# Start-up of the first layer: pacing of the first weight loads, and the split of the normalised activations between ScalarE and VectorE

A Trainium2 kernel in raw Bass, reviewed for correctness before it was run.

## The reference

~~~python
import jax, jax.numpy as jnp
from jax import lax
import numpy as np
D_MODEL = 1024
BATCH = 1
SEQ = 256
DEPTH = 2
N_BRANCH = 4
MIX_W = 256
SGU_GROUPS = 4
SGU_CHUNK = 128
N_Q_HEADS = 4
N_KV_HEADS = 2
HEAD_DIM = 64
WINDOW = 128
ROT_DIM = HEAD_DIM // 4
ROPE_THETA = 500000.0
SHORT_CONV = 3
CONFORMER_CONV = 31
N_GROUPS = 4
EXPERTS_PER_GROUP = 4
N_EXPERTS = N_GROUPS * EXPERTS_PER_GROUP
TOP_K = 2
D_EXPERT = 256
EPS = 1e-6
IN_WIDTHS = (MIX_W, MIX_W,
             N_Q_HEADS * HEAD_DIM, N_KV_HEADS * HEAD_DIM, N_KV_HEADS * HEAD_DIM,
             MIX_W, MIX_W, MIX_W,
             MIX_W, MIX_W)
D_IN = sum(IN_WIDTHS)
kernel_name = 'hybrid_gated_branches_hier_moe'
def rmsnorm(x, g):
    xf = x.astype(jnp.float32)
    y = xf * lax.rsqrt(jnp.mean(xf * xf, axis=-1, keepdims=True) + EPS)
    return (y * g.astype(jnp.float32)).astype(x.dtype)
def layernorm(x, g, b):
    xf = x.astype(jnp.float32)
    mu = jnp.mean(xf, axis=-1, keepdims=True)
    xc = xf - mu
    var = jnp.mean(xc * xc, axis=-1, keepdims=True)
    y = xc * lax.rsqrt(var + EPS) * g.astype(jnp.float32) + b.astype(jnp.float32)
    return y.astype(x.dtype)
def causal_dwconv(x, w):
    k, c = w.shape
    return lax.conv_general_dilated(x, w[:, None, :], window_strides=(1,), padding=[(k - 1, 0)],
                                    dimension_numbers=('NWC', 'WIO', 'NWC'), feature_group_count=c)
def split_cols(p):
    outs, start = [], 0
    for w in IN_WIDTHS:
        outs.append(p[..., start:start + w])
        start += w
    return outs
def rope_tables(positions):
    inv = ROPE_THETA ** (-jnp.arange(0, ROT_DIM, 2, dtype=jnp.float32) / ROT_DIM)
    ang = positions.astype(jnp.float32)[..., None] * inv
    return jnp.cos(ang)[:, :, None, :], jnp.sin(ang)[:, :, None, :]
def apply_partial_rope(x, cos, sin):
    half = ROT_DIM // 2
    x1 = x[..., :half].astype(jnp.float32)
    x2 = x[..., half:ROT_DIM].astype(jnp.float32)
    rot = jnp.concatenate([x1 * cos - x2 * sin, x2 * cos + x1 * sin], axis=-1).astype(x.dtype)
    return jnp.concatenate([rot, x[..., ROT_DIM:]], axis=-1)
def sgu_mixer(u, v, ln_g, ln_b, w_s, b_s):
    bsz, s, _ = u.shape
    nc = s // SGU_CHUNK
    u = jax.nn.gelu(u)
    v = layernorm(jax.nn.gelu(v), ln_g, ln_b)
    vc = v.reshape(bsz, nc, SGU_CHUNK, SGU_GROUPS, MIX_W // SGU_GROUPS)
    causal = jnp.tril(jnp.ones((SGU_CHUNK, SGU_CHUNK), dtype=bool))
    w = jnp.where(causal[None], w_s, 0)
    z = jnp.einsum('gts,bnsgc->bntgc', w, vc) + b_s.T[None, None, :, :, None]
    return u * z.reshape(bsz, s, MIX_W)
def swa_sink_attention(q, k, v, qn_g, kn_g, sinks, cos, sin):
    bsz, s, _ = q.shape
    nb = s // WINDOW
    grp = N_Q_HEADS // N_KV_HEADS
    q = apply_partial_rope(rmsnorm(q.reshape(bsz, s, N_Q_HEADS, HEAD_DIM), qn_g), cos, sin)
    k = apply_partial_rope(rmsnorm(k.reshape(bsz, s, N_KV_HEADS, HEAD_DIM), kn_g), cos, sin)
    v = v.reshape(bsz, s, N_KV_HEADS, HEAD_DIM)
    qb = q.reshape(bsz, nb, WINDOW, N_KV_HEADS, grp, HEAD_DIM)
    def band(t):
        tb = t.reshape(bsz, nb, WINDOW, N_KV_HEADS, HEAD_DIM)
        prev = jnp.pad(tb, ((0, 0), (1, 0), (0, 0), (0, 0), (0, 0)))[:, :-1]
        return jnp.concatenate([prev, tb], axis=2)
    kb, vb = band(k), band(v)
    sc = jnp.einsum('bnqhgd,bnkhd->bnhgqk', qb, kb, preferred_element_type=jnp.float32) * (HEAD_DIM ** -0.5)
    qi = jnp.arange(WINDOW)[:, None]
    ki = jnp.arange(2 * WINDOW)[None, :]
    diff = qi + WINDOW - ki
    in_win = (diff >= 0) & (diff < WINDOW)
    first = (jnp.arange(nb) == 0)[:, None, None]
    valid = in_win[None] & ~(first & (ki < WINDOW)[None])
    sc = jnp.where(valid[None, :, None, None], sc, -jnp.inf)
    sink = sinks.astype(jnp.float32).reshape(N_KV_HEADS, grp)[None, None, :, :, None, None]
    m = jnp.maximum(jnp.max(sc, axis=-1, keepdims=True), sink)
    p = jnp.exp(sc - m)
    p = p / (jnp.sum(p, axis=-1, keepdims=True) + jnp.exp(sink - m))
    o = jnp.einsum('bnhgqk,bnkhd->bnqhgd', p.astype(vb.dtype), vb)
    return o.reshape(bsz, s, N_Q_HEADS * HEAD_DIM)
def short_conv_mixer(b_gate, c_gate, xin, w3):
    return c_gate * causal_dwconv(b_gate * xin, w3)
def conformer_conv(a, gate, w31, b31, cn_g, cn_b):
    y = a * jax.nn.sigmoid(gate)
    y = causal_dwconv(y, w31) + b31
    return jax.nn.silu(layernorm(y, cn_g, cn_b))
def mixing_block(h, cos, sin, w_in, sgu_ln_g, sgu_ln_b, sgu_w, sgu_b, q_norm_g, k_norm_g, sinks,
                 conv3_w, conv31_w, conv31_b, cnorm_g, cnorm_b, w_branch, w_gate, b_gate, w_o):
    bsz, s, _ = h.shape
    a_u, a_v, b_q, b_k, b_v, c_b, c_c, c_x, d_a, d_g = split_cols(h @ w_in)
    y_a = sgu_mixer(a_u, a_v, sgu_ln_g, sgu_ln_b, sgu_w, sgu_b)
    y_b = swa_sink_attention(b_q, b_k, b_v, q_norm_g, k_norm_g, sinks, cos, sin)
    y_c = short_conv_mixer(c_b, c_c, c_x, conv3_w)
    y_d = conformer_conv(d_a, d_g, conv31_w, conv31_b, cnorm_g, cnorm_b)
    ys = jnp.stack([y_a, y_b, y_c, y_d], axis=2)
    gates = jax.nn.sigmoid(h @ w_gate + b_gate).reshape(bsz, s, N_BRANCH, D_MODEL)
    merged = jnp.einsum('bsnc,ncd,bsnd->bsd', ys, w_branch, gates)
    return merged @ w_o
def hier_moe(h, w_group, b_group, w_expert, b_expert, w_e_gate, w_e_up, w_e_down):
    bsz, s, d = h.shape
    t = h.reshape(-1, d)
    g_logits = (t @ w_group + b_group).astype(jnp.float32)
    g_idx = jnp.argmax(g_logits, axis=-1)
    g_w = jnp.take_along_axis(jax.nn.softmax(g_logits, axis=-1), g_idx[:, None], axis=-1)
    e_logits = (t @ w_expert + b_expert).astype(jnp.float32).reshape(-1, N_GROUPS, EXPERTS_PER_GROUP)
    e_in = jnp.take_along_axis(e_logits, g_idx[:, None, None], axis=1)[:, 0]
    top_v, top_i = lax.top_k(e_in, TOP_K)
    top_w = jax.nn.softmax(top_v, axis=-1) * g_w
    expert_id = g_idx[:, None] * EXPERTS_PER_GROUP + top_i
    combine = jnp.sum(jax.nn.one_hot(expert_id, N_EXPERTS, dtype=jnp.float32) * top_w[..., None], axis=1)
    hid = jax.nn.silu(jnp.einsum('td,edf->tef', t, w_e_gate)) * jnp.einsum('td,edf->tef', t, w_e_up)
    out = jnp.einsum('tef,efd,te->td', hid, w_e_down, combine.astype(t.dtype))
    return out.reshape(bsz, s, d)
def setup_inputs(seed: int = 0) -> dict:
    key = jax.random.key(seed)
    ks = jax.random.split(key, 32)
    L = DEPTH
    f32 = jnp.float32
    def nrm(k, shape, scale):
        return jax.random.normal(k, shape, dtype=f32) * scale
    def gain(k, shape):
        return 1.0 + nrm(k, shape, 0.02)
    return {
        'x': nrm(ks[0], (BATCH, SEQ, D_MODEL), 1.0),
        'positions': jnp.broadcast_to(jnp.arange(SEQ, dtype=jnp.int32)[None], (BATCH, SEQ)),
        'norm1_g': gain(ks[1], (L, D_MODEL)),
        'w_in': nrm(ks[2], (L, D_MODEL, D_IN), D_MODEL ** -0.5),
        'sgu_ln_g': gain(ks[3], (L, MIX_W)),
        'sgu_ln_b': nrm(ks[4], (L, MIX_W), 0.02),
        'sgu_w': nrm(ks[5], (L, SGU_GROUPS, SGU_CHUNK, SGU_CHUNK), SGU_CHUNK ** -0.5),
        'sgu_b': gain(ks[6], (L, SGU_GROUPS, SGU_CHUNK)),
        'q_norm_g': gain(ks[7], (L, HEAD_DIM)),
        'k_norm_g': gain(ks[8], (L, HEAD_DIM)),
        'sinks': nrm(ks[9], (L, N_Q_HEADS), 0.5),
        'conv3_w': nrm(ks[10], (L, SHORT_CONV, MIX_W), SHORT_CONV ** -0.5),
        'conv31_w': nrm(ks[11], (L, CONFORMER_CONV, MIX_W), CONFORMER_CONV ** -0.5),
        'conv31_b': nrm(ks[12], (L, MIX_W), 0.02),
        'cnorm_g': gain(ks[13], (L, MIX_W)),
        'cnorm_b': nrm(ks[14], (L, MIX_W), 0.02),
        'w_branch': nrm(ks[15], (L, N_BRANCH, MIX_W, D_MODEL), MIX_W ** -0.5),
        'w_gate': nrm(ks[16], (L, D_MODEL, N_BRANCH * D_MODEL), D_MODEL ** -0.5),
        'b_gate': nrm(ks[17], (L, N_BRANCH * D_MODEL), 0.02),
        'w_o': nrm(ks[18], (L, D_MODEL, D_MODEL), D_MODEL ** -0.5),
        'norm2_g': gain(ks[19], (L, D_MODEL)),
        'w_group': nrm(ks[20], (L, D_MODEL, N_GROUPS), D_MODEL ** -0.5),
        'b_group': nrm(ks[21], (L, N_GROUPS), 0.01),
        'w_expert': nrm(ks[22], (L, D_MODEL, N_EXPERTS), D_MODEL ** -0.5),
        'b_expert': nrm(ks[23], (L, N_EXPERTS), 0.01),
        'w_e_gate': nrm(ks[24], (L, N_EXPERTS, D_MODEL, D_EXPERT), D_MODEL ** -0.5),
        'w_e_up': nrm(ks[25], (L, N_EXPERTS, D_MODEL, D_EXPERT), D_MODEL ** -0.5),
        'w_e_down': nrm(ks[26], (L, N_EXPERTS, D_EXPERT, D_MODEL), D_EXPERT ** -0.5),
    }
def reference(x, positions, norm1_g, w_in, sgu_ln_g, sgu_ln_b, sgu_w, sgu_b, q_norm_g, k_norm_g, sinks,
              conv3_w, conv31_w, conv31_b, cnorm_g, cnorm_b, w_branch, w_gate, b_gate, w_o,
              norm2_g, w_group, b_group, w_expert, b_expert, w_e_gate, w_e_up, w_e_down):
    cos, sin = rope_tables(positions)
    for l in range(DEPTH):
        h = rmsnorm(x, norm1_g[l])
        x = x + mixing_block(h, cos, sin, w_in[l], sgu_ln_g[l], sgu_ln_b[l], sgu_w[l], sgu_b[l],
                             q_norm_g[l], k_norm_g[l], sinks[l], conv3_w[l], conv31_w[l], conv31_b[l],
                             cnorm_g[l], cnorm_b[l], w_branch[l], w_gate[l], b_gate[l], w_o[l])
        h = rmsnorm(x, norm2_g[l])
        x = x + hier_moe(h, w_group[l], b_group[l], w_expert[l], b_expert[l],
                         w_e_gate[l], w_e_up[l], w_e_down[l])
    return x
_drawn_inputs = setup_inputs
def setup_inputs(seed=0):
    import zlib
    import numpy as np
    out = dict(_drawn_inputs(seed))
    spreads = {}
    factors = {'sgu_ln_g': 20.708,
     'sgu_ln_b': 13.836,
     'q_norm_g': 4.017,
     'k_norm_g': 6.623,
     'sinks': 69.518,
     'cnorm_g': 12.097,
     'cnorm_b': 12.986,
     'b_gate': 3.25,
     'b_group': 90.123,
     'b_expert': 20.924,
     'sgu_b': 5.951,
     'norm2_g': 3.518}
    for name, (base, spread) in spreads.items():
        noise = np.random.default_rng([zlib.crc32(name.encode()), seed]).standard_normal(out[name].shape)
        drawn = base * np.exp(spread * noise) if base else spread * noise
        out[name] = __import__('jax').numpy.asarray(drawn.astype(out[name].dtype))
    for name, factor in factors.items():
        out[name] = (out[name] * factor).astype(out[name].dtype)
    return out
~~~

## The kernel before

This version passed the check below.

Parts that the change does not touch are left out, as marked.

~~~python
from contextlib import ExitStack
import numpy as np
import concourse.bass as bass
from concourse import mybir
F32 = mybir.dt.float32
F32R = mybir.dt.float32r
I32 = mybir.dt.int32
ALU = mybir.AluOpType
ACT = mybir.ActivationFunctionType
AX = mybir.AxisListType.X
P = 128
EPS = 1e-6
ROPE_THETA = 500000.0
NEG = -1.0e30
RAW = 4
RAW_M = 6
PART = 4
UNIT = 2048
DMAS = 2
def trunk(nc, x_in, positions, norm1_g, w_in, sgu_ln_g, sgu_ln_b, sgu_w, sgu_b, q_norm_g, k_norm_g, sinks,
          conv3_w, conv31_w, conv31_b, cnorm_g, cnorm_b, w_branch, w_gate, b_gate, w_o,
          norm2_g, w_group, b_group, w_expert, b_expert, w_e_gate, w_e_up, w_e_down, out):
    DEPTH, D, D_IN = w_in.shape
    SEQ = x_in.shape[1]
    T = SEQ // P
    KT = D // P
    NBR, MIX = w_branch.shape[1], w_branch.shape[2]
    CT = MIX // P
    GS = sgu_w.shape[1]
    HD = q_norm_g.shape[1]
    NQ = sinks.shape[1]
    NKV = (D_IN - 7 * MIX - NQ * HD) // (2 * HD)
    NH = NQ + NKV
    ROT = HD // 4
    HALF = ROT // 2
    K3, K31 = conv3_w.shape[1], conv31_w.shape[1]
    NG = w_group.shape[2]
    NE = w_expert.shape[2]
    EPG = NE // NG
    F = w_e_gate.shape[3]
    FT = F // P
    NR = NG + NE
    assert (T, KT, CT, GS, NQ, NG, EPG, FT) == (2, 8, 2, 4, 4, 4, 4, 2) and SEQ == 256
    units_a = [("in", b, h) for b in range(4) for h in range(2)] + [("in_last", 4, h) for h in range(2)]
    GB = [0, 2, 4, 6, 1, 3, 5, 7]
# ... lines 46 to 52 left out
    PART_H = (0, 1, 2, 3, 1, 2)
    NA, NM = len(units_a), len(units_m)
    SKIP = NM - len(units_h)
    assert all(n % r == 0 for n, r in ((NA, RAW), (NA, PART), (NM, RAW_M), (NM, PART)))
    G0, O0 = 10, 32
    GQ = [n for n, u in enumerate(units_a) if u[0] == "gate_q"]
    YU = [n for n, u in enumerate(units_a) if u[0] == "branch"]
    AHEAD = PART - 1
# ... lines 61 to 63 left out
    class At:
# ... lines 65 to 78 left out
        def free(self, n, first):
            deep = RAW if self.moe and first and n < RAW or not self.moe and (n >= RAW or self.l == 0) else RAW_M
            return self.unit(n) + 1 + RAW - deep
        def landed(self, n):
            layers = (self.l + 1 if self.raw(n) < RAW else 0) if self.moe else self.l
            ring = RAW_M if self.moe else RAW
            whole = NM // RAW_M if self.half else 1
            return 16 * DMAS * (layers * (NA // RAW) + self.passes * (NM // RAW_M) + n // ring + whole)
    with ExitStack() as ctx:
        def sb(name, shape, dt=F32):
            return ctx.enter_context(nc.sbuf_tensor(name, shape, dt))
        def raw_at(slot):
            return raw[:, slot, :] if slot < RAW else mid[:, (slot - RAW) * UNIT:(slot - RAW + 1) * UNIT]
        def sem(name):
            return ctx.enter_context(nc.semaphore(name))
# ... lines 94 to 123 left out
        NROW = K31 + 3 + K3
        rows = sb("rows", [NROW, MIX])
        BR = NBR * KT
# ... lines 127 to 181 left out
        tab = sb("tab", [P, 3, 10], I32)
        h_hi = a_hi[:, :].rearrange("p (k s) -> p k s", k=KT)
        h_lo = a_lo[:, :].rearrange("p (k s) -> p k s", k=KT)
        g_hi = y_lo[:, 2:4, :].rearrange("p a s -> p (a s)").rearrange("p (k s) -> p k s", k=KT)
# ... lines 186 to 217 left out
        Y_BANKS = ((4, 5), (6, 7), (4, 5), (6, 7), (1, 2), (3, 0), (4, 5), (6, 7))
        Y_AFTER = {2: 0, 3: 1, 6: 2, 7: 3}
        O_BANKS = ((1, 2), (3, 0))
        X_BANKS = ((6, 7), (4, 5))
        GT_BANKS = (6, 7, 2, 3, 0, 4, 5, 1)
        small_bank, cw_bank = 1, 2
        LG, RANK, COUNT, POSB = (0, 32), (64, 72), 80, 256
        bank = [ctx.enter_context(nc.psum_tensor(f"bank{i}", [P, 512], F32)) for i in range(8)]
        landed = [sem(f"landed{i}") for i in range(RAW_M)]
        hi_done = sem("hi_done")
        split_done = sem("split_done")
        unit_used = sem("unit_used")
        x_loaded, pos_loaded = [sem(f"x_loaded{t}") for t in range(T)], sem("pos_loaded")
        par_g = sem("par_g")
        par_a, par_r = sem("par_a"), sem("par_r")
        pool_consts = sem("pool_consts")
# ... lines 234 to 240 left out
        MAXP = NG + 3
        DVE_STEPS = 165
# ... lines 243 to 260 left out
        def _(sp):
            for t in range(T):
                sp.dma_start(x[:, t, :], x_in[0, P * t:P * t + P, :]).then_inc(x_loaded[t], 16)
            def norm_gains(l):
                sp.dma_start(g1[:, :], norm1_g[l].rearrange("(p c) -> p c", c=KT)).then_inc(par_g, 16)
            def mixer_parameters(l):
                sp.dma_start(lng[:, :], row(sgu_ln_g, l)).then_inc(par_a, 16)
# ... lines 268 to 288 left out
            def load_half(at, l, e0):
                for n, (kind, i, h) in enumerate(units_h):
# ... lines 291 to 293 left out
                    for j in range(2):
                        for q in range(2):
# ... lines 296 to 300 left out
                            else:
                                d = dst[:, o:o + 512]
                                s = w_e_down[l, e0 + i, P * j:P * j + P, 512 * q:512 * q + 512]
                            sp.dma_start(d, s).then_inc(landed[slot], 16)
            def load(at, n, kind, i, h, l, e=None, first=False):
                slot = at.raw(n)
                if first and RAW <= n < RAW_M:
                    sp.wait_ge(S("y_lo_done"), 4 * (l + 1))
                else:
                    sp.wait_ge(split_done, at.free(n, first))
                dst = raw_at(slot)
                for j in range(DMAS):
# ... lines 313 to 319 left out
                                                                       512 * i:512 * i + 256]
                    elif kind == "gate":
                        d = dst.rearrange("p (c m) -> p c m", c=4)[:, 2 * j:2 * j + 2, :]
                        s = w_gate[l].rearrange("(p c) m -> p c m", c=KT)[:, 4 * h + 2 * j:4 * h + 2 * j + 2,
                                                                         512 * i:512 * i + 512]
                    elif kind == "gate_q":
                        d = dst[:, 512 * j:512 * j + 512]
                        s = w_gate[l].rearrange("(p c) m -> p c m", c=KT)[:, 2 * h + j, 512 * i:512 * i + 512]
                    elif kind == "branch":
                        d = dst.rearrange("p (r m) -> p r m", m=256)[:, 4 * j:4 * j + 4, :]
                        s = w_branch[l].rearrange("n (c p) m -> p (n c) m", p=P)[:, 4 * j:4 * j + 4, 256 * i:256 * i + 256]
                    elif kind == "out":
                        d = dst[:, 1024 * j:1024 * j + 1024]
                        s = w_o[l, P * (i + j):P * (i + j + 1), :]
                    elif kind == "gu":
                        d = dst[:, 1024 * j:1024 * j + 1024].rearrange("p (c f) -> p c f", c=4)
                        w = (w_e_gate, w_e_up)[j]
                        s = w[l, e].rearrange("(p c) f -> p c f", c=KT)[:, 4 * h:4 * h + 4, :]
                    else:
                        d = dst[:, 1024 * j:1024 * j + 1024]
                        s = w_e_down[l, e, P * j:P * j + P, :]
                    sp.dma_start(d, s).then_inc(landed[slot], 16)
            def first_units(at, l, n0=0):
                for n in range(n0, AHEAD):
                    load(at, n, *units_a[n], l)
            load(At(0, 0, False), 0, *units_a[0], 0)
            norm_gains(0)
            first_units(At(0, 0, False), 0, 1)
            load(At(0, 0, False), AHEAD, *units_a[AHEAD], 0)
            sp.dma_start(posi[:, :], positions[0].rearrange("(t p) -> p t", p=P),
                         allow_slow_non_contiguous=True).then_inc(pos_loaded, 16)
            mixer_parameters(0)
            router_parameters(0)
            sp.wait_ge(S("tab_zero"), 1)
            for l in range(DEPTH):
                before = sp.value_load(tab[0:1, 0, 9:10], min_val=0, max_val=DEPTH * MAXP) if l else 0
                at = At(l, before, False)
                for n in range(AHEAD if l else AHEAD + 1, NA):
                    load(at, n, *units_a[n], l)
                at = At(l, before, True)
                for n, (kind, i, h) in enumerate(units_m):
                    load(at, n, kind, i, h, l, i, first=True)
                with sp.Fori(1, NG - 1) as g:
                    at = At(l, before + g, True)
                    for n, (kind, i, h) in enumerate(units_m):
                        load(at, n, kind, i, h, l, g * EPG + i)
                sp.wait_ge(S("tab_ready"), l + 1)
                lastp = sp.value_load(tab[0:1, 0, 7:8], min_val=NG, max_val=MAXP - 1)
                with sp.Fori(NG - 1, lastp) as p:
                    e0 = sp.value_load(tab[0:1, 1, bass.ds(p, 1)], min_val=0, max_val=NE - 2)
                    load_half(At(l, before + p, True, True), l, e0)
                load_half(At(l, before + lastp, True, True), l, NE - 2)
                npass = sp.value_load(tab[0:1, 0, 8:9], min_val=NG + 1, max_val=MAXP)
                if l < DEPTH - 1:
                    nxt = l + 1
# ... lines 375 to 385 left out
            sp.wait_ge(par_a, 16 * 14 * DEPTH)
            sp.wait_ge(par_g, 16 * DEPTH)
            sp.wait_ge(par_r, 16 * 5 * DEPTH)
            sp.wait_ge(stored, 16 * 2 * T)
# ... lines 390 to 457 left out
        @block.scalar
        def _(act):
            a = nc.scalar
            def hi(at, n, ring=None):
                slot = at.raw(n)
                act.wait_ge(landed[slot], at.landed(n))
                act.wait_ge(unit_used, at.ring(n) if ring is None else ring)
                w = width(n, at.moe)
                a.activation(w_hi[:, at.part(n), 0:w], raw_at(slot)[:, 0:w], ACT.Copy).then_inc(hi_done, at.count(n))
            def used(at, n):
                act.wait_ge(unit_used, at.unit(n) + PART + 1)
            def pass_tokens(half, slot, inc=1):
                a.activation(g_hi[:, 4 * half:4 * half + 4, :], xg[:, 4 * half:4 * half + 4, bass.ds(slot, P)],
                             ACT.Copy).then_inc(S("gp_hi"), inc)
            def square(t, h):
                a.activation(sq_dump[:, t, 512 * h:512 * h + 512], x[:, t, 512 * h:512 * h + 512], ACT.Square,
                             scale=float(D ** -0.5), accum_out=ssqh[:, t, h:h + 1]).then_inc(S("n1_ssq"), 1)
            def columns_apart():
                a.activation(xn[:, 1, :, :], x[:, 1, :].rearrange("q (p c) -> q c p", c=KT), ACT.Copy).then_inc(S("n1_xa"), 1)
            act.wait_ge(pool_consts, 1)
            a.activation(warm[:, 0:1], ones[0:1, 0:1], ACT.Square)
            act.wait_ge(S("ssq_zero"), 1)
            for t in range(T):
                act.wait_ge(x_loaded[t], 16)
                a.activation(sq_dump[:, t, :], x[:, t, :], ACT.Square, scale=float(D ** -0.5),
                             accum_out=ssqh[:, t, 0:1]).then_inc(S("n1_ssq"), 2)
            columns_apart()
            act.wait_ge(S("tab_zero"), 1)
            for l in range(DEPTH):
                act.wait_ge(par_g, 16 * (l + 1))
                for k in range(KT):
                    act.wait_ge(S("n1_t"), 4 * l + k % 4 + 1)
                    if k >= 4:
                        act.wait_ge(S("h_lo_done"), KT * l + k - 3)
                    a.activation(h_hi[:, k, :], bank[4 + k % 4][:, 256 * (k // 4):256 * (k // 4) + 256], ACT.Identity,
                                 scale=g1[:, k:k + 1]).then_inc(S("h_hi_done"), 1)
                    if l == 0 and k == 2:
                        hi(At(0, 0, False), 0)
                before = act.value_load(tab[0:1, 0, 9:10], min_val=0, max_val=DEPTH * MAXP) if l else 0
                at = At(l, before, False)
                if l == 0:
                    hi(at, 1)
                hi(at, 2)
                if l == 0:
                    hi(at, AHEAD)
                    act.wait_ge(S("angles"), 1)
                    a.activation(cos_sin[:, :, :, :], rope[:, 0, 0:2, 0:2, :], ACT.Sin).then_inc(S("rope_ready"), 1)
                for n in range(AHEAD if l else AHEAD + 1, 6):
                    hi(at, n)
                used(at, 1)
                a.activation(u_t[:, :], bank[0][:, :], ACT.Gelu_apprx_tanh).then_inc(S("win_act"), 1)
                for t in range(T):
                    last = a.activation(v_n[:, t, :], bank[1][:, MIX * t:MIX * t + MIX], ACT.Gelu_apprx_tanh,
                                        accum_out=v_mu[:, t:t + 1])
                last.then_inc(S("win_act"), 1)
                hi(at, 6)
                hi(at, 7)
                used(at, 3)
                for t in range(T):
                    a.activation(qkv[:, t, :], bank[2 + t][:, :], ACT.Copy).then_inc(S("win_act"), 1)
                hi(at, 8)
                hi(at, 9)
                hi(at, 10)
                used(at, 5)
                a.activation(c_b[:, :, :].rearrange("p c s -> p (c s)"), bank[0][:, :], ACT.Copy).then_inc(S("win_act"), 1)
# ... lines 523 to 530 left out
                def gate(i):
# ... lines 532 to 535 left out
                    for f in range(4):
                        if i == 6 and f == 0:
                            act.wait_ge(S("o_done"), l + 1)
                        k = 4 * h + f
# ... lines 540 to 582 left out
                act.wait_ge(S("dln_done"), l + 1)
                a.activation(dn[1], dn[1], ACT.Exp, scale=-0.5).then_inc(S("dr0_done"), 1)
                act.wait_ge(S("dx_done"), l + 1)
                for c in range(CT):
                    a.activation(d_sig[:, c, :], d_acc[:, c, :], ACT.Silu, bias=cols[:, c, K31 + 2:K31 + 3],
                                 scale=cols[:, c, K31 + 1:K31 + 2]).then_inc(S("yd_done"), 1)
                act.wait_ge(S("yd_done"), CT * (l + 1))
                a.activation(y_hi[:, 3, :], d_sig[:, :, :].rearrange("p c s -> p (c s)"), ACT.Copy).then_inc(S("y_hi_done"), 1)
# ... lines 591 to 593 left out
                def merged_hi(k):
                    used(at, GQ[k // 2])
                    act.wait_ge(S("m_sum"), KT * l + k + 1)
                    a.activation(h_hi[:, k, :], prod[:, k % 2, 2, :], ACT.Copy).then_inc(S("m_hi_done"), 1)
                hi(at, 27)
                gate(6)
# ... lines 600 to 618 left out
                def square_mid(t, h):
                    act.wait_ge(S("x_mid"), 4 * l + 2 * t + h + 1)
                    a.activation(sq_dump[:, t, 512 * h:512 * h + 512], x[:, t, 512 * h:512 * h + 512], ACT.Square,
                                 scale=float(D ** -0.5), accum_out=ss2[:, t, h:h + 1]).then_inc(S("n2_ssq"), 1)
                def rows_hi(t, s0, s1):
                    a.activation(xt_hi[t][:, :, s0:s1], x[:, t, KT * s0:KT * s1].rearrange("q (p c) -> q c p", c=KT),
# ... lines 625 to 649 left out
                for t in range(T):
                    a.activation(diag[:, t, :], ident[:, :], ACT.Identity, scale=r1[:, 17, t:t + 1]).then_inc(S("diag_done"), 1)
                act.wait_ge(S("count_done"), l + 1)
                a.activation(cnt[:, 0:2, :].rearrange("p i g -> p (i g)"), bank[small_bank][:, COUNT:COUNT + 2 * NG],
                             ACT.Copy).then_inc(S("cnt_read"), 1)
                act.wait_ge(par_r, 16 * 5 * (l + 1))
                def first_tokens(k):
                    act.wait_ge(S("g_tp"), KT * l + k + 1)
                    a.activation(g_hi[:, k, :], bank[GT_BANKS[k]][:, 0:P], ACT.Identity,
                                 scale=g2[:, k:k + 1]).then_inc(S("g0_hi"), 1)
                def keep_tokens(k):
                    act.wait_ge(S("g0_lo"), KT * l + k + 1)
                    a.activation(xg[:, k, :], bank[GT_BANKS[k]][:, :], ACT.Identity,
                                 scale=g2[:, k:k + 1]).then_inc(S("g_act"), 1)
                for k in range(4):
                    first_tokens(k)
# ... lines 666 to 676 left out
                def expert_pass(at, PP, tile_next, next_slot, first, half_next=False):
                    ahead = At(l, PP + 1, True, half_next)
                    def silu(e):
                        act.wait_ge(unit_used, at.unit((1, 3, 6, 9)[e]) + PART + 1)
                        if not first and e == 0:
                            act.wait_ge(S("rcur_done"), PP + 1)
                        a.activation(sil[:, e % 2, :], bank[6 + e % 2][:, 0:F], ACT.Silu,
                                     scale=rslot[:, 0:1] if first else rcur).then_inc(S("sil_done"), 1)
                    def hidden(e):
                        act.wait_ge(S("hid_tp"), EPG * PP + e + 1)
# ... lines 687 to 724 left out
                def half_pass(at, PP, tile_next, next_slot, final):
                    ahead = At(l, PP + 1, True, not final)
                    def silu(e):
                        act.wait_ge(unit_used, at.unit((1, 3)[e]) + PART + 1)
                        if e == 0:
                            act.wait_ge(S("rcur_done"), PP + 1)
                        a.activation(sil[:, e, :], bank[6 + e][:, 0:F], ACT.Silu, scale=rcur).then_inc(S("sil_done"), 2)
                    def hidden(e):
                        act.wait_ge(S("hid_tp"), EPG * PP + 2 * e + 2)
# ... lines 734 to 760 left out
                with act.Fori(NG - 1, lastp) as p:
                    tile_next = act.value_load(tab[0:1, 0, bass.ds(p + 1, 1)], min_val=0, max_val=NG - 1)
                    half_pass(At(l, before + p, True, True), before + p, bass.ds(tile_next, 1), tile_next * P, False)
                half_pass(At(l, before + lastp, True, True), before + lastp, None, None, True)
                if l < DEPTH - 1:
                    for i in range(2 * T):
# ... lines 767 to 770 left out
        def _(dve):
# ... lines 772 to 793 left out
            def rstd_rows(l):
# ... lines 795 to 798 left out
                def diagonal(t):
                    dve.wait_ge(S("n1_rs"), T * l + t + 1)
                    v.tensor_scalar(diag[:, t, :], ident[:, :], rs1[:, t:t + 1], None, ALU.mult).then_inc(S("n1_d"), 1)
                v.tensor_copy(xn[:, 0, :, :], x[:, 0, :].rearrange("q (p c) -> q c p", c=KT)).then_inc(S("n1_x"), 1)
                mean_square_in(0)
# ... lines 804 to 812 left out
            def rope_angles():
                dve.wait_ge(pos_loaded, 16)
                ang = rope[:, 0, 0:2, 0:2, :]
                cyc = rope[:, 1, 0:2, 0:2, :]
                posf = v_mu
                step.do(v.tensor_copy(posf[:, :], posi[:, :]))
                inv = [float(np.float32(ROPE_THETA ** (-2.0 * j / ROT))) for j in range(HALF)]
                for j in range(HALF):
                    step.do(v.tensor_scalar(ang[:, 1, :, j], posf[:, :], inv[j], None, ALU.mult))
                step.do(v.tensor_scalar(cyc[:, 1], ang[:, 1], float(np.float32(1 / (2 * np.pi))), None, ALU.mult))
                step.do(v.tensor_scalar(cyc[:, 0], cyc[:, 1], 0.25, None, ALU.add))
                big = float(1.5 * 2 ** 23)
                step.do(v.tensor_scalar(cyc, cyc, big, None, ALU.add))
                step.do(v.tensor_scalar(cyc, cyc, big, None, ALU.subtract))
                step.do(v.tensor_copy(ang[:, 0], ang[:, 1]))
                c1 = 6.28125
                c2 = float(np.float32(np.floor((2 * np.pi - c1) * 2 ** 20) / 2 ** 20))
                c3 = float(np.float32(2 * np.pi - c1 - c2))
                for c in (c1, c2, c3):
                    step.do(v.scalar_tensor_tensor(out=ang, in0=cyc, scalar=-c, in1=ang, op0=ALU.mult, op1=ALU.add))
                step.do(v.tensor_scalar(ang[:, 0], ang[:, 0], float(np.float32(np.pi / 2)), None, ALU.add))
                pi = float(np.float32(3.1415925))
                v.tensor_scalar(ang, ang, pi, -pi, ALU.min, ALU.max).then_inc(S("angles"), 1)
            def first_tables():
                dve.wait_ge(pool_consts, 27)
                step.do(v.memset(tab_f[:, 0, NG - 1:MAXP], float(NG - 1)))
                step.do(v.memset(tab_f[:, 1:3, NG - 1:MAXP], float(EPG * (NG - 1))))
            for l in range(DEPTH):
                for k in range(KT):
                    dve.wait_ge(S("h_hi_done"), KT * l + k + 1)
                    v.scalar_tensor_tensor(out=h_lo[:, k, :], in0=bank[4 + k % 4][:, 256 * (k // 4):256 * (k // 4) + 256],
                                           scalar=g1[:, k:k + 1], in1=h_hi[:, k, :].bitcast(F32),
                                           op0=ALU.mult, op1=ALU.subtract).then_inc(S("h_lo_done"), 1)
                    if l == 0 and k == 2:
                        lo(At(0, 0, False), 0)
                before = dve.value_load(tab[0:1, 0, 9:10], min_val=0, max_val=DEPTH * MAXP) if l else 0
                at = At(l, before, False)
                lo(at, 1)
                lo(at, 2)
                if l == 0:
                    lo(at, 3)
                    rope_angles()
                    first_tables()
                    n_first = step.n
                step.at(n_first + DVE_STEPS * l)
                if l:
                    lo(at, 3)
                lo(at, 4)
                lo(at, 5)
                dve.wait_ge(S("sgw_tp"), l + 1)
                v.tensor_tensor(sgw_t[:, :, :], bank[4][:, :].rearrange("p (g t) -> p g t", g=GS),
                                bc(upto[:, :], [P, GS, P], 1), ALU.mult).then_inc(S("sgw_done"), 1)
                dve.wait_ge(S("cols_tp"), l + 1)
                v.tensor_copy(pcols[:, :], bank[5][:, 0:CT * NROW + BR + KT]).then_inc(S("cols_done"), 1)
                dve.wait_ge(par_r, 16 * 5 * (l + 1))
                dve.wait_ge(S("cols_done"), l + 1)
                v.tensor_tensor(wrs[:, :, :], wr[:, :, :], bc(g2c, [P, KT, NR], 2), ALU.mult).then_inc(S("wrs_done"), 1)
                dve.wait_ge(S("win_act"), 7 * l + 2)
                step.do(v.tensor_scalar(v_mu[:, :], v_mu[:, :], -1.0 / MIX, None, ALU.mult))
                for t in range(T):
                    step.do(v.tensor_scalar(v_n[:, t, :], v_n[:, t, :], v_mu[:, t:t + 1], None, ALU.add))
                v_sq = y_tmp[:, :].rearrange("p (t c) -> p t c", t=T)
                step.do(v.tensor_tensor(v_sq, v_n[:, :, :], v_n[:, :, :], ALU.mult))
# ... lines 876 to 927 left out
                for k in range(K3):
                    for c in range(CT):
                        w = cols[:, c, K31 + 3 + k:K31 + 4 + k]
                        src = bx[:, c, k:k + SEQ]
                        if k == 0:
                            last = v.tensor_scalar(yc[:, c, :], src, w, None, ALU.mult)
                        else:
                            last = v.scalar_tensor_tensor(out=yc[:, c, :], in0=src, scalar=w, in1=yc[:, c, :],
# ... lines 936 to 970 left out
                step.do(v.tensor_tensor(st[:, 3, :, :], bc(snk[:, :], [P, T, NQ], 1), st[:, 0, :, :], ALU.subtract))
                v.tensor_scalar(st[:, 1, :, :], st[:, 0, :, :], -1.0, None, ALU.mult).then_inc(S("mx_done"), 1)
                lo(at, 16)
                lo(at, 17)
# ... lines 975 to 1109 left out
                def select(t):
                    v.tensor_scalar(sel[:, t, :], iota[:, :], pos[:, t:t + 1], None, ALU.is_equal).then_inc(S("sel_done"), 1)
                dve.wait_ge(S("o_half"), l + 1)
                add_mid(0, 0)
# ... lines 1114 to 1130 left out
                wi = lambda i: bc(widx[:, i, :], [P, T, NG], 1)
                v.tensor_scalar(r1[:, 2, :], gm, -1.0, None, ALU.mult).then_inc(S("gm_done"), 1)
                dve.wait_ge(S("goh_done"), T * (l + 1))
                step.do(v.tensor_tensor(lq[:, :, :], widx[:, 3:5, :], bc(goh[:, 1, :], [P, 2, NG], 1), ALU.mult))
# ... lines 1135 to 1197 left out
                def pass_table():
                    dve.wait_ge(S("cnt_read"), l + 1)
                    step.do(v.tensor_tensor(cnt[:, 0, :], cnt[:, 0, :], cnt[:, 1, :], ALU.add))
                    step.do(v.tensor_scalar(cnt[:, 2:4, :], cnt[:, 0:2, :], float(P), None, ALU.is_gt))
                    step.mark(v.tensor_reduce(tab_f[:, 1, 8:9], cnt[:, 2:4, :].rearrange("p i g -> p (i g)"), AX, ALU.add))
                    step.do(v.tensor_tensor(over, over_t[:, :, :, :], bc(cnt[:, 2:4, :], [P, 3, 2, NG], 1), ALU.mult))
                    step.mark(v.tensor_scalar(tab_f[:, 0, 7:8], tab_f[:, 1, 8:9], float(NG), None, ALU.add))
                    step.do(v.tensor_reduce(over_s, over, AX, ALU.add))
                    step.mark(v.tensor_tensor(tab_f[:, :, NG - 1:NG + 1], over_s, over_0[:, :, :], ALU.add))
                    step.do(v.tensor_scalar(tab_f[:, 0, 8:9], tab_f[:, 0, 7:8], 1.0, None, ALU.add))
                    step.do(v.tensor_tensor(tab_f[:, 0, 9:10], tab_f[:, 0, 9:10], tab_f[:, 0, 8:9], ALU.add))
                    v.tensor_copy(tab[:, :, :], tab_f[:, :, :]).then_inc(S("tab_ready"), 1)
                dve.wait_ge(S("cw_read"), l + 1)
                cwf2 = cwt.rearrange("p q e -> p (q e)")
                def expert_pass(at, PP, g, tile_next, first, half_next=False):
# ... lines 1213 to 1250 left out
                    else:
                        dve.wait_ge(S("posb_read"), l + 1)
                    v.tensor_scalar(sel_t, posb[:, :], icol[:, g:g + 1], None, ALU.is_equal)
                    result_lo(PP)
                def result_lo(PP):
# ... lines 1256 to 1260 left out
                def half_pass(at, PP, tile, tile_next, weights, final):
# ... lines 1262 to 1284 left out
                    dve.wait_ge(S("scattered"), PP)
                    v.tensor_scalar(sel_t, posb[:, :], icol[:, tile], None, ALU.is_equal)
                    if not final:
                        lo(ahead, 1)
# ... lines 1289 to 1299 left out
                with dve.Fori(NG - 1, lastp) as p:
# ... lines 1301 to 1303 left out
                    half_pass(At(l, before + p, True, True), before + p, bass.ds(tile, 1), tile_next * P,
                              [bass.ds(cw + e, 1) for e in range(2)], False)
                half_pass(At(l, before + lastp, True, True), before + lastp, slice(NG - 1, NG), None,
                          [slice(NE - 2 + e, NE - 1 + e) for e in range(2)], True)
                for i in range(2 * T):
# ... lines 1309 to 1319 left out
        def _(pe):
# ... lines 1321 to 1329 left out
                s = at.part(n)
                return [w[:, s, :].rearrange(shape, **kw) for w in (w_hi, w_lo)]
            def both(pair, *ix):
                return [w[(slice(None),) + ix] for w in pair]
            def keep_warm(b, n):
                for _ in range(n):
                    mm(bank[b][:, 0:P], ones[:, :], ones[:, :], start=True, stop=True)
            H = [h_hi, h_lo]
            pe.wait_ge(pool_consts, 3)
            pe.wait_ge(S("zero_done"), 1)
            pe.wait_ge(S("tab_zero"), 1)
            for l in range(DEPTH):
                keep_warm(4, 14 if l else 11)
                def scaled_turn(t, k):
                    c = 256 * (k // 4) + P * t
                    return mm(bank[4 + k % 4][:, c:c + P], xn[:, t, k, :], diag[:, t, :], start=True, stop=True,
                              skip_group_check=True)
                pe.wait_ge(S("n1_x"), l + 1)
                if l == 0:
                    pe.wait_ge(S("n1_d"), 1)
                    for k in range(KT):
                        scaled_turn(0, k)
                    pe.wait_ge(S("n1_xa"), 1)
                    pe.wait_ge(S("n1_d"), T)
                    for k in range(4):
                        scaled_turn(1, k)
                        scaled_turn(1, k + 4).then_inc(S("n1_t"), 1)
                    keep_warm(3, 6)
                else:
                    pe.wait_ge(S("n1_xa"), l + 1)
                    pe.wait_ge(S("n1_d"), T * (l + 1))
                    for k in range(4):
                        for kk in (k, k + 4):
                            for t in range(T):
                                last = scaled_turn(t, kk)
                        last.then_inc(S("n1_t"), 1)
                before = pe.value_load(tab[0:1, 0, 9:10], min_val=0, max_val=DEPTH * MAXP) if l else 0
                at = At(l, before, False)
                def parameter_columns():
                    if l == 0:
                        pe.wait_ge(pool_consts, 27)
                    pe.wait_ge(par_a, 16 * 14 * (l + 1))
                    for g in range(GS):
                        last = tp(bank[4][:, P * g:P * g + P], sgw[:, g, :], ident[:, :])
                    last.then_inc(S("sgw_tp"), 1)
                    for c in range(CT):
                        last = tp(bank[5][:, NROW * c:NROW * c + NROW], rows[:, P * c:P * c + P], ident[0:NROW, 0:NROW])
                    last = tp(bank[5][:, CT * NROW:CT * NROW + BR + KT], brow[:, :], ident[0:BR + KT, 0:BR + KT])
                    last.then_inc(S("cols_tp"), 1)
                def tokens(job, b2, k, t, first, last, col=0, n=512, shared=False):
                    return three(bank[job][:, col:col + n], both(H, k, slice(P * t, P * t + P)), b2, first, last, shared)
                def channels(job, wp, k, kk, f, first, last):
                    fb = f % 2
                    return three(bank[job][:, 256 * fb:256 * fb + 256], both(wp, kk, slice(P * f, P * f + P)),
                                 both(H, k), first and fb == 0, last, True)
                def first_products(at, n, h, wp):
                    ks = [4 * h + kk for kk in range(4)]
                    pe.wait_ge(hi_done, at.unit(n) + 1)
                    for kk, k in enumerate(ks):
                        pe.wait_ge(S("h_lo_done"), KT * l + k + 1)
                        for hp in H:
                            for f in range(2):
                                mm(bank[0][:, 256 * f:256 * f + 256], wp[0][:, kk, P * f:P * f + P], hp[:, k, :],
                                   start=k == 0 and f == 0 and hp is h_hi, stop=False, skip_group_check=True)
                            for t in range(T):
                                mm(bank[1][:, 256 * t:256 * t + 256], hp[:, k, P * t:P * t + P], wp[0][:, kk, 256:512],
                                   start=k == 0 and t == 0 and hp is h_hi, stop=False, skip_group_check=True)
                    ready(at, n)
                    for kk, k in enumerate(ks):
                        for f in range(2):
                            mm(bank[0][:, 256 * f:256 * f + 256], wp[1][:, kk, P * f:P * f + P], h_hi[:, k, :],
                               start=False, stop=k == KT - 1, skip_group_check=True)
                        for t in range(T):
                            last = mm(bank[1][:, 256 * t:256 * t + 256], h_hi[:, k, P * t:P * t + P], wp[1][:, kk, 256:512],
                                      start=False, stop=k == KT - 1, skip_group_check=True)
                    return last
                for b in range(4):
                    for h in range(2):
                        n = 2 * b + h
                        if h == 0 and b >= 2:
                            pe.wait_ge(S("win_act"), 7 * l + 2 * (b - 1))
                        if n == 2:
                            parameter_columns()
                        wp = parts(at, n, "p (c m) -> p c m", c=4)
                        if l == 0 and b == 0:
                            first_products(at, n, h, wp).then_inc(unit_used, 1)
                            continue
                        ready(at, n)
                        for kk in range(4):
                            k = 4 * h + kk
                            fi, la = k == 0, k == KT - 1
                            if b == 0:
# ... lines 1422 to 1424 left out
                                for t in range(T):
                                    last = tokens(1, both(wp, kk, slice(256, 512)), k, t, fi and t == 0, la,
                                                  256 * t, 256, True)
                            elif b == 1:
# ... lines 1429 to 1435 left out
                for h in range(2):
                    ready(at, 8 + h)
                    wp = [w[:, 0:4, :] for w in parts(at, 8 + h, "p (c m) -> p c m", c=8)]
                    for kk in range(4):
                        for f in range(2):
                            last = channels(0, wp, 4 * h + kk, kk, f, h == 0 and kk == 0, 4 * h + kk == KT - 1)
                    last.then_inc(unit_used, 1)
                def gate_free(b, i):
                    if b == 0 and i == 0:
                        pe.wait_ge(S("win_act"), 7 * l + 6)
                    elif b == 0:
                        pe.wait_ge(S("win_dve"), 2 * l + 1)
                    elif b == 1 and i == 0:
                        pe.wait_ge(S("win_dve"), 2 * l + 2)
                    elif b == 1:
# ... lines 1451 to 1453 left out
                def gate_unit(b, n, k0, tiles):
                    ready(at, n)
                    wp = parts(at, n, "p (c m) -> p c m", c=4)
                    for kk in range(tiles):
                        k = k0 + kk
                        for f in range(4):
                            if k == 0 and f % 2 == 0:
                                gate_free(b, f // 2)
                            last = channels((2 * b + f // 2 + 1) % 4, wp, k, kk, f, k == 0, k == KT - 1)
# ... lines 1463 to 1535 left out
                Y = [y_hi, y_lo]
# ... lines 1537 to 1701 left out
                G = [g_hi, g_lo]
                HD_ = [hd_hi, hd_lo]
# ... lines 1704 to 1818 left out
_INS = ['x', 'positions', 'norm1_g', 'w_in', 'sgu_ln_g', 'sgu_ln_b', 'sgu_w', 'sgu_b', 'q_norm_g', 'k_norm_g', 'sinks',
        'conv3_w', 'conv31_w', 'conv31_b', 'cnorm_g', 'cnorm_b', 'w_branch', 'w_gate', 'b_gate', 'w_o',
        'norm2_g', 'w_group', 'b_group', 'w_expert', 'b_expert', 'w_e_gate', 'w_e_up', 'w_e_down']
def kernel(**inputs):
# ... lines 1823 to 1826 left out
    for name in _INS:
        a = np.ascontiguousarray(inputs[name])
        arrays[f"in_{name}"] = a
        args.append(nc.dram_tensor(f"in_{name}", a.shape, mybir.dt.from_np(a.dtype), kind="ExternalInput").ap())
    args.append(nc.dram_tensor("out_x", inputs["x"].shape, F32, kind="ExternalOutput").ap())
# ... lines 1832 to 1835 left out
~~~

## The change

The change shortens the path to the first matmuls of layer 0. The sync queue holds back later weight units until part of unit 0 has arrived, so that unit 0 and the inputs get the DMA engines first. ScalarE rounds unit 0 as soon as it lands, and VectorE makes the high parts of activation tiles 0 and 1 itself, so ScalarE starts at tile 2. Semaphore counts are adjusted so that all later waits keep their values, and the PE warm-up is cut from six matmuls to four.

~~~diff
--- before.py
+++ after.py
@@ -343,8 +343,9 @@
                 for n in range(n0, AHEAD):
                     load(at, n, *units_a[n], l)
             load(At(0, 0, False), 0, *units_a[0], 0)
             norm_gains(0)
+            sp.wait_ge(landed[0], 16)
             first_units(At(0, 0, False), 0, 1)
             load(At(0, 0, False), AHEAD, *units_a[AHEAD], 0)
             sp.dma_start(posi[:, :], positions[0].rearrange("(t p) -> p t", p=P),
                          allow_slow_non_contiguous=True).then_inc(pos_loaded, 16)
@@ -481,19 +482,18 @@
                 act.wait_ge(x_loaded[t], 16)
                 a.activation(sq_dump[:, t, :], x[:, t, :], ACT.Square, scale=float(D ** -0.5),
                              accum_out=ssqh[:, t, 0:1]).then_inc(S("n1_ssq"), 2)
             columns_apart()
+            hi(At(0, 0, False), 0)
             act.wait_ge(S("tab_zero"), 1)
             for l in range(DEPTH):
                 act.wait_ge(par_g, 16 * (l + 1))
-                for k in range(KT):
+                for k in range(0 if l else 2, KT):
                     act.wait_ge(S("n1_t"), 4 * l + k % 4 + 1)
                     if k >= 4:
                         act.wait_ge(S("h_lo_done"), KT * l + k - 3)
                     a.activation(h_hi[:, k, :], bank[4 + k % 4][:, 256 * (k // 4):256 * (k // 4) + 256], ACT.Identity,
-                                 scale=g1[:, k:k + 1]).then_inc(S("h_hi_done"), 1)
-                    if l == 0 and k == 2:
-                        hi(At(0, 0, False), 0)
+                                 scale=g1[:, k:k + 1]).then_inc(S("h_hi_done"), 3 if l == 0 and k == 2 else 1)
                 before = act.value_load(tab[0:1, 0, 9:10], min_val=0, max_val=DEPTH * MAXP) if l else 0
                 at = At(l, before, False)
                 if l == 0:
                     hi(at, 1)
@@ -838,13 +838,20 @@
                 step.do(v.memset(tab_f[:, 0, NG - 1:MAXP], float(NG - 1)))
                 step.do(v.memset(tab_f[:, 1:3, NG - 1:MAXP], float(EPG * (NG - 1))))
             for l in range(DEPTH):
                 for k in range(KT):
-                    dve.wait_ge(S("h_hi_done"), KT * l + k + 1)
+                    if l == 0 and k < 2:
+                        dve.wait_ge(par_g, 16)
+                        dve.wait_ge(S("n1_t"), k + 1)
+                        v.tensor_scalar(h_hi[:, k, :], bank[4 + k][:, 0:256], g1[:, k:k + 1], None,
+                                        ALU.mult).then_inc(S("h_hi_first"), 1)
+                        dve.wait_ge(S("h_hi_first"), k + 1)
+                    else:
+                        dve.wait_ge(S("h_hi_done"), KT * l + k + 1)
                     v.scalar_tensor_tensor(out=h_lo[:, k, :], in0=bank[4 + k % 4][:, 256 * (k // 4):256 * (k // 4) + 256],
                                            scalar=g1[:, k:k + 1], in1=h_hi[:, k, :].bitcast(F32),
                                            op0=ALU.mult, op1=ALU.subtract).then_inc(S("h_lo_done"), 1)
-                    if l == 0 and k == 2:
+                    if l == 0 and k == 3:
                         lo(At(0, 0, False), 0)
                 before = dve.value_load(tab[0:1, 0, 9:10], min_val=0, max_val=DEPTH * MAXP) if l else 0
                 at = At(l, before, False)
                 lo(at, 1)
@@ -1353,9 +1360,9 @@
                     pe.wait_ge(S("n1_d"), T)
                     for k in range(4):
                         scaled_turn(1, k)
                         scaled_turn(1, k + 4).then_inc(S("n1_t"), 1)
-                    keep_warm(3, 6)
+                    keep_warm(3, 4)
                 else:
                     pe.wait_ge(S("n1_xa"), l + 1)
                     pe.wait_ge(S("n1_d"), T * (l + 1))
                     for k in range(4):
~~~

## The check

The check is the build for the chip, then a run in the instruction-level simulator with its race detector on. The run must end, and the outputs must be finite and agree with the reference within bounds. The ways it can end:

A. it passes
B. a data race: two accesses to the same memory (SBUF, PSUM or DRAM) that nothing orders, a PSUM bank conflict among them
C. a semaphore race: a wait that different increments can meet, or an increment or clear that is not ordered with a wait and can change what the wait sees
D. deadlock or hang: instructions wait on each other for ever, whether the build finds the cycle, the simulator stops, or the run times out
E. NaN or inf turns up in an output or on the way
F. wrong values: finite, but they differ from the reference by more than the check allows
G. a read of memory that was never written or still holds another tile's data, or an access out of bounds
H. the build refuses the kernel: no space, an operand or instruction that the hardware rules do not allow, or a check of the builder such as low-precision accumulation
I. the chip stops the program with an error

## The review, before the run

**SP pacing wait, the least trusted place.** `sp.wait_ge(landed[0], 16)` follows `load(At(0, 0, False), 0, ...)`. With `DMAS = 2`, that load issues two transfers, and each ends in `.then_inc(landed[slot], 16)` on `landed[0]`. Nothing waits between them, so both are in flight and the total is 32.

A threshold of 16 can be met by j=0 alone or by j=1 alone. On the chip it can also be met by partial counts from both. The Trainium skill's DMA page says that DMAs on one queue are not ordered in completion, and that two in-flight DMAs sharing a semaphore make intermediate counts ambiguous.

The other visible waits on DMA semaphores take a full count:
- ACT waits for `at.landed(0)` = 16·2·(0+0+0+1) = 32.
- `par_a` is awaited at 16·14·(l+1) and `par_r` at 16·5·(l+1).
- `x_loaded` has one semaphore per tile, and `landed` one per slot.

The new wait guards no data, so no stale bytes follow from it. The wait itself is still ambiguous, which is what a semaphore-race check looks for. It would be safe only if the detector treats same-queue completions as FIFO.

**Counts on `h_hi_done`.** In layer 0, ACT skips k=0 and 1, adds 3 at k=2, then 1 for each of k=3..7. The total is 8. DVE waits for 3, 4, … 8 on k=2..7, and layer 1 still starts from 8. All increments come from ACT in order. Safe.

**`h_hi` tiles 0 and 1.** DVE writes, increments `h_hi_first`, waits for `k + 1`, then reads for `h_lo`. The same-engine read-after-write is therefore guarded. PE reads after `h_lo_done`, which follows both writes. Later ACT rewrites through `merged_hi` come after PE use.

**PSUM banks 4 to 7.**
- `n1_t` ≥ k+1 comes after both `scaled_turn(1, k)` and `scaled_turn(1, k + 4)`, so PE has finished with bank 4+k before DVE reads it.
- ACT returns to bank 4 at k=4 only after `h_lo_done` ≥ 1, and to bank 5 at k=5 after ≥ 2. DVE has finished both of its reads by then.
- ACT at k=2 reads bank 6 while DVE is on bank 4 or 5.
- `keep_warm(3, 4)` touches bank 3 only.
- `parameter_columns` reuses banks 4 and 5 after `first_products` has waited for all eight `h_lo_done` counts.

**`g1`.** DVE now waits for `par_g` ≥ 16, which one DMA supplies. The next layer's `norm_gains` must already follow DVE's `h_lo` reads of `g1`.

**Earlier `hi(…, 0)`.** ACT waits for the full 32 and then writes part 0 of `w_hi`. The matching `lo` moves to k=3 and still follows it. A hidden alias of `w_hi` with start-up scratch could race. However, the old position came before PE had necessarily finished tiles 3 and 7, so `xn` cannot share all of that slot.

**Deadlock.** SP's wait needs only DMAs that are already issued. The x tiles and `g1` are issued before it. ACT's earlier `hi` needs unit 0 and `unit_used` ≥ 1, which VectorE's start-up memset of `bx` supplies. PE's `n1_t` needs DVE diagonals that are queued before the loop. No cycle appears.

**Build.** `S("h_hi_first")` is a new name. It works if `S` creates semaphores on demand, and that code is not shown. DVE already writes `h_lo` in the layout the matmuls read, so its write to `h_hi` is legal on the same terms.

**Numerics.** The high part is still the rounded product. The low part subtracts the stored high part from the same product, so the sum is preserved.

**Chances:** A 25%, B 6%, C 60%, D 2%, E 1%, F 1%, G 1%, H 3%, I 1%.

Forecast: C

## The result

The version failed with a semaphore race.

~~~text
SemaphoreRace: SP (I-59) waits for semaphore $100 landed0 >= 16, which can be met by SP (I-55) (incremented it to 16) and also by SP (I-56) (incremented it to 32): on hardware the wait may pass after either.
~~~

## The repair

A later version passed the same check. Against the failing version:

~~~diff
--- before.py
+++ after.py
@@ -338,19 +338,19 @@
                     else:
                         d = dst[:, 1024 * j:1024 * j + 1024]
                         s = w_e_down[l, e, P * j:P * j + P, :]
                     sp.dma_start(d, s).then_inc(landed[slot], 16)
             def first_units(at, l, n0=0):
                 for n in range(n0, AHEAD):
                     load(at, n, *units_a[n], l)
             load(At(0, 0, False), 0, *units_a[0], 0)
             norm_gains(0)
-            sp.wait_ge(landed[0], 16)
+            sp.wait_ge(x_loaded[1], 16)
             first_units(At(0, 0, False), 0, 1)
             load(At(0, 0, False), AHEAD, *units_a[AHEAD], 0)
             sp.dma_start(posi[:, :], positions[0].rearrange("(t p) -> p t", p=P),
                          allow_slow_non_contiguous=True).then_inc(pos_loaded, 16)
             mixer_parameters(0)
             router_parameters(0)
             sp.wait_ge(S("tab_zero"), 1)
             for l in range(DEPTH):
                 before = sp.value_load(tab[0:1, 0, 9:10], min_val=0, max_val=DEPTH * MAXP) if l else 0
~~~

## Why

The fault is one line added to the sync queue's start-up:

`sp.wait_ge(landed[0], 16)`

It stands after `load(At(0, 0, False), 0, *units_a[0], 0)` and `norm_gains(0)`. With `DMAS = 2`, the loop `for j in range(DMAS):` in `load` issues two DMAs for unit 0. Each ends in `.then_inc(landed[slot], 16)` on `landed[0]`, and no wait stands between them. `norm_gains` adds only to `par_g`.

The arithmetic follows the message. The semaphore starts at 0, and the first two increments on it are those of unit 0:
- one DMA, the tool's I-55, "incremented it to 16";
- the other, I-56, "incremented it to 32".

The wait, I-59, asks for 16, which is half of what is in flight. Both DMAs are issued before the wait, and nothing fixes which finishes first. Either one alone would bring the count to 16 if it finished first. The tool says this directly: the wait "can be met by SP (I-55)" and "also by SP (I-56)", and "on hardware the wait may pass after either". The Trainium skill's DMA page adds that two DMAs sharing a semaphore can even fill the count between them from partial engine completions.

The other visible waits on `landed` do not have this flaw. ScalarE's `hi` waits for `at.landed(n)`, which for unit 0 of layer 0 is 16·2·1 = 32, the sum of both DMAs.

The repair changes one line, to `sp.wait_ge(x_loaded[1], 16)`. In the lines shown, `x_loaded[1]` receives a single increment of 16, from the one DMA of `x[:, 1, :]`. So 16 is its full count, and only that DMA can meet the wait. This is a cure and not a silenced check, because the wait now has one meaning.

The repair does change what the pacing waits for. Units 1 to 3 now start after the second input tile has landed, not after a count of 16 from unit 0's two DMAs. Keeping the old target with `sp.wait_ge(landed[0], 32)` would also name a full count. That form was not run, and it could hold the later units back longer than the failing wait did.

The rest of the change has nothing to do with this failure:
- the earlier `hi(At(0, 0, False), 0)`;
- ScalarE's loop from `k = 2` with its increment of 3;
- VectorE's writes of `h_hi` under `h_hi_first`;
- the move of `lo` to `k == 3`;
- `keep_warm(3, 4)`.

The repair diff leaves them all as they are, and the repaired version passes. The runs do not settle which of the three pacing forms is fastest, or how much any of them gains.

## On a chip

By the code, this wait would probably do no harm to values on a chip: it guards no data, units 1 to 3 go to other slots, and the reader of unit 0 shown, `hi`, waits for the full 32. Only the pacing would be uncertain, since by the skill's DMA page a count of 16 with two DMAs in flight does not say which bytes have landed. No chip run is shown.

## The review in hindsight

The review named the right line and chose the right letter. The deciding step was to multiply out `DMAS = 2` against `.then_inc(landed[slot], 16)`: "Nothing waits between them, so both are in flight and the total is 32." It then set the threshold of 16 against that total and against the full counts used by the other waits. It also kept two questions apart: "The new wait guards no data, so no stale bytes follow from it", and yet the wait is ambiguous.

It left one door open, "It would be safe only if the detector treats same-queue completions as FIFO", and gave a pass 25%. The DMA page it had just used says completion on a queue is not FIFO, so that door could have been shut further. This is a matter of degree and not an error.

Its clearances of `h_hi_done`, banks 4 to 7 and the early `hi` agree with the repaired version, which passes with those lines unchanged.

## What to carry to other kernels

When a wait is added on a DMA semaphore, count every increment issued on it up to that point, landed or still in flight, including loops hidden in a helper such as `load`. Where no wait stands between those DMAs, the threshold should equal that running total, because with several DMAs in flight a smaller one can be met by more than one of them. This holds for a wait used only for pacing too: the race detector judges which increment meets the wait, not whether data depends on it. A semaphore with a single DMA behind it, such as `x_loaded[1]` here, makes a clean pacing signal.
